# A change to a kernel

A Trainium2 kernel in Tile for eight cores. Each change is traced through the code before it is run; then its result is given, and at the end why.

## The inputs

From the reference program:

~~~python
D_MODEL = 1024
BATCH = 1
SEQ = 512
DEPTH = 2
N_MIXERS = 2
HEAD_SIZE = 64
N_HEADS = D_MODEL // HEAD_SIZE
DECAY_LORA = max(32, int(round(D_MODEL ** 0.5 * 1.8 / 32)) * 32)
AAA_LORA = max(32, int(round(D_MODEL ** 0.5 * 1.8 / 32)) * 32)
GATE_LORA = max(32, int(round(D_MODEL ** 0.8 * 0.6 / 32)) * 32)
D_FF = int(round(8 * D_MODEL / 3 / 256)) * 256
CONV_WIDTH = 31
N_RWKV = (DEPTH + 1) // 2
N_CONV = DEPTH // 2
RMS_EPS = 1e-6
LN_EPS = 1e-5
GN_EPS = 64e-5
L2_EPS = 1e-12
kernel_name = 'hybrid_rwkv7_conformer_macaron'
_first_inputs = setup_float32
_narrow_inputs = setup_float32
~~~

The reference program's inputs, by name, type and shape, before any split over the cores:

~~~text
x: bfloat16 [1, 512, 1024]
norm_gains: bfloat16 [2, 3, 1024]
ffn_w_gate: bfloat16 [2, 2, 1024, 2816]
ffn_w_up: bfloat16 [2, 2, 1024, 2816]
ffn_w_down: bfloat16 [2, 2, 2816, 1024]
rwkv_mu: bfloat16 [1, 6, 1024]
rwkv_w_rkv: bfloat16 [1, 3, 1024, 1024]
rwkv_w0: bfloat16 [1, 1024]
rwkv_w1: bfloat16 [1, 1024, 64]
rwkv_w2: bfloat16 [1, 64, 1024]
rwkv_a0: bfloat16 [1, 1024]
rwkv_a1: bfloat16 [1, 1024, 64]
rwkv_a2: bfloat16 [1, 64, 1024]
rwkv_g1: bfloat16 [1, 1024, 160]
rwkv_g2: bfloat16 [1, 160, 1024]
rwkv_k_k: bfloat16 [1, 1024]
rwkv_k_a: bfloat16 [1, 1024]
rwkv_r_k: bfloat16 [1, 16, 64]
rwkv_ln_gain: bfloat16 [1, 1024]
rwkv_ln_bias: bfloat16 [1, 1024]
rwkv_w_out: bfloat16 [1, 1024, 1024]
conv_w_in: bfloat16 [1, 1024, 2048]
conv_b_in: bfloat16 [1, 2048]
conv_dw: bfloat16 [1, 31, 1024]
conv_dw_b: bfloat16 [1, 1024]
conv_ln_gain: bfloat16 [1, 1024]
conv_ln_bias: bfloat16 [1, 1024]
conv_w_out: bfloat16 [1, 1024, 1024]
conv_b_out: bfloat16 [1, 1024]
final_norm: bfloat16 [1024]
~~~

## The kernel

This version passes the check below. Parts that the changes do not touch are left out, as marked.

~~~python
from contextlib import ExitStack
import numpy as np
from concourse import mybir
import concourse.bass as bass
BF = mybir.dt.bfloat16
F32 = mybir.dt.float32
ACT = mybir.ActivationFunctionType
OP = mybir.AluOpType
AX = ("core_a", "core_b", "hbm")
D = 1024
KT = 8
HT = 256
NQ = 2
F_LOC = 352
FT = [(0, 128), (128, 128), (256, 96)]
CDEC = float(np.exp(-0.5))
def input_shard_spec():
    return {
        "ffn_w_gate": (None, None, None, AX),
        "ffn_w_up": (None, None, None, AX),
        "ffn_w_down": (None, None, None, AX),
        "rwkv_w_rkv": (None, None, None, AX),
# ... lines 23 to 44 left out
def _consts():
    s = np.arange(64)
    strict = (s[None, :] > s[:, None]).astype(np.float32)
    incl = (s[None, :] >= s[:, None]).astype(np.float32)
    m_main = np.tile(np.concatenate([strict, incl], 1), (2, 1))
    m_b = np.tile(strict, (2, 1))
    m_a = np.tile(strict.T, (2, 1))
    blk = np.kron(np.eye(2, dtype=np.float32), np.ones((64, 64), np.float32))
    return np.concatenate([m_main, m_b, m_a, blk], 1)
def kernel(tc, ins, outs):
    nc = tc.nc
    with ExitStack() as es:
# ... lines 57 to 61 left out
        pA = es.enter_context(tc.psum_pool(name="pa", bufs=4))
        pS = es.enter_context(tc.psum_pool(name="ps", bufs=2))
        pC = es.enter_context(tc.psum_pool(name="pc", bufs=2))
        with tc.manual_schedule(engines={nc.gpsimd.engine, nc.tensor.engine}):
            _body(tc, nc, ins, outs, wp, tp, qp, fp, up, pA, pS, pC)
def _body(tc, nc, ins, outs, wp, tp, qp, fp, up, pA, pS, pC):
    V, S, G, PE = nc.vector, nc.scalar, nc.gpsimd, nc.tensor
    def wt(shape, dt, name):
        return wp.tile(shape, dt, name=name)
    def tt(shape, dt, tag):
        return tp.tile(shape, dt, tag=tag, name=tag)
    def t1(shape, dt, tag):
        return qp.tile(shape, dt, tag=tag, name=tag)
    def psA(shape, dt=F32):
        return pA.tile(shape, dt, tag="A", name="pA")
    def psS(shape, dt=F32):
        return pS.tile(shape, dt, tag="S", name="pS")
    def psC(shape, dt=F32):
        return pC.tile(shape, dt, tag="C", name="pC")
# ... lines 81 to 86 left out
    xn = up.tile([128, 4, D], BF, tag="xn", name="xn")
    wg, wu, wd = {}, {}, {}
    bg = []
    def back(ins_, lag=2):
        if len(bg) >= lag:
            tc.add_manual_dep(
                ins_.ins,
                bg[-lag].ins.name,
                mybir.DependencyInfo(mybir.DependencyClass.Sync, mybir.DependencyReason.DATA),
                reason="background loads run two at a time",
            )
        bg.append(ins_)
    def now(ins_):
        pass
    def load_gu(l, i, how, step=4):
        a = fp.tile([128, KT, F_LOC], BF, tag="wg", name=f"wg{l}{i}")
        b = fp.tile([128, KT, F_LOC], BF, tag="wu", name=f"wu{l}{i}")
        ga = ins["ffn_w_gate"][l, i].rearrange("(k p) f -> p k f", p=128)
        ua = ins["ffn_w_up"][l, i].rearrange("(k p) f -> p k f", p=128)
        for k in range(0, KT, step):
            how(nc.sync.dma_start(out=a[:, k : k + step, :], in_=ga[:, k : k + step, :]))
            how(nc.sync.dma_start(out=b[:, k : k + step, :], in_=ua[:, k : k + step, :]))
        wg[l, i], wu[l, i] = a, b
    def load_d(l, i, how):
        src = ins["ffn_w_down"][l, i].rearrange("(r f) c -> r f c", f=F_LOC)
        t = fp.tile([128, 8, 2, 128], BF, tag="wda", name=f"wda{l}{i}")
        for h in range(2):
            how(
                nc.sync.dma_start(
                    out=t[:, 4 * h : 4 * h + 4].rearrange("p r j c -> p r (j c)"),
                    in_=src[4 * h : 4 * h + 4, 0:256, :].rearrange("r (p j) c -> p r (j c)", j=2),
                )
            )
        t2 = fp.tile([96, 8, 128], BF, tag="wdb", name=f"wdb{l}{i}")
        how(nc.sync.dma_start(out=t2[:], in_=src[:, 256:352, :].rearrange("r p c -> p r c")))
        wd[l, i] = (t, t2)
# ... lines 123 to 150 left out
    def prow_load(name, ap, n):
        prm[name] = row[0]
        nc.sync.dma_start(out=prow[row[0] : row[0] + n, :], in_=ap)
        row[0] += n
# ... lines 155 to 166 left out
    prow_load(
        "cb_in",
        ins["conv_b_in"][0].rearrange("(two d) -> two d", two=2)[:, bass.ds(pid * 128, 128)],
        2,
    )
    NR = row[0]
# ... lines 173 to 185 left out
    def late():
        load_gu(1, 0, back, 2)
        load_d(1, 0, back)
        wci = wt([128, KT, 2, 128], BF, "wci")
        wci_src = ins["conv_w_in"][0].rearrange("(k p) (two c) -> p k two c", p=128, two=2)
        for two in range(2):
            back(nc.sync.dma_start(out=wci[:, :, two, :], in_=wci_src[:, :, two, bass.ds(pid * 128, 128)]))
        cwo = wt([128, KT, 128], BF, "cwo")
        back(nc.sync.dma_start(out=cwo[:], in_=ins["conv_w_out"][0].rearrange("(k p) c -> p k c", p=128)))
        return wci, cwo
    m_main = wt([128, 128], BF, "m_main")
    m_b = wt([128, 64], BF, "m_b")
# ... lines 198 to 209 left out
    d0 = wt([128, 4, 64], F32, "d0")
    prmT = wt([128, 64], F32, "prmT")
    muT = wt([128, 56], BF, "muT")
    gfull = wt([128, KT], F32, "gfull")
    def col(name, j=0):
        c = prm[name] + j
        return prmT[:, c : c + 1]
    XG = [[wt([128, KT, HT], BF, f"xg{b}{q}") for q in range(NQ)] for b in range(2)]
    HG = [[[wt([128, KT, HT], BF, f"hg{b}{q}{f}") for f in range(3)] for q in range(NQ)] for b in range(1)]
    SSG = [[wt([128, 8, 2], F32, f"ssg{b}{q}") for q in range(NQ)] for b in range(2)]
    LW = [wt([64, HT], BF, f"lw{q}") for q in range(NQ)]
    LA = [wt([64, HT], BF, f"la{q}") for q in range(NQ)]
    LG = [wt([80, 2, HT], BF, f"lg{q}") for q in range(NQ)]
    CSG = [wt([128, 8, 4], F32, f"csg{q}") for q in range(NQ)]
    FG = [wt([128, 2, 8, 128], BF, f"fg{q}") for q in range(NQ)]
    xr = [wt([128, HT], F32, f"xr{q}") for q in range(NQ)]
    shared = [t[:] for b in XG for t in b] + [t[:] for b in HG for q in b for t in q]
    shared += [t[:] for b in SSG for t in b] + [t[:] for l in (LW, LA, LG, CSG, FG) for t in l]
    NSEM = 60
    with tc.collective(replica_groups=[list(range(8))], shared_outs=shared, sems=NSEM) as cc:
        sem_i = [0]
        def send(pairs):
            sem = cc.sems[sem_i[0]]
            sem_i[0] += 1
            tot = 0
            for dst, src, pat, kw in pairs:
                tot += cc.remote_dma_broadcast_einops(dst, src, remote_sem=sem, repeat=pat, **kw)
            cc.wait_inc(sem, tot, acquire=[p[0] for p in pairs])
        AG = "R p f -> S p R f"
        def rsqrt_small(src, n, mul, eps, tag):
            a = tt([128, n], F32, tag + "a")
            V.tensor_scalar(a[:], src, mul, eps, OP.mult, OP.add)
            r = tt([128, n], F32, tag + "r")
            G.tensor_tensor(r[:], a[:], nhalf[:, 0:n], OP.pow)
            return r
        def bcast_tok(r, tag):
            dg = tt([128, HT], BF, tag + "d")
            for j in range(2):
                V.tensor_scalar(dg[:, j * 128 : (j + 1) * 128], ident[:], r[:, j : j + 1], None, OP.mult)
            p = psS([128, HT])
            PE.matmul(p[:], ones[:], dg[:], start=True, stop=True)
            o = tt([128, HT], BF, tag + "b")
            S.copy(o[:], p[:])
            return o
        def send_x(b, q, gcol):
            xg = tt([128, HT], BF, "xgs")
            V.tensor_scalar(xg[:], xr[q][:], gcol, None, OP.mult)
            send([(XG[b][q][:], xg[:], AG, {})])
        def square(q):
            sq = tt([128, HT], BF, "sq")
            S.activation(sq[:], xr[q][:], ACT.Square)
            return sq
        def send_ss(b, q, sq):
            p = psS([128, 2])
            for j in range(2):
                PE.matmul(p[:, j : j + 1], sq[:, j * 128 : (j + 1) * 128], ones[:, 0:1], start=True, stop=True)
            ss = tt([128, 2], F32, "ssl")
            V.tensor_copy(ss[:], p[:])
            send([(SSG[b][q][:], ss[:], AG, {})])
        def rstd(b, q):
            t = tt([128, 2], F32, "sst")
            V.tensor_reduce(t[:], SSG[b][q][:].rearrange("p r j -> p j r"), mybir.AxisListType.X, OP.add)
            return rsqrt_small(t[:], 2, 1.0 / D, 1e-6, "rs")
        FCOL = (slice(0, 256, 2), slice(1, 256, 2), slice(256, 352))
        def gate_act(f, p, rb):
            n = FT[f][1]
            s = tt([128, HT], BF, "gu_s")
            V.tensor_tensor(s[0:n], p[0:n], rb[0:n], OP.mult)
            sg = tt([128, HT], BF, "gu_g")
            S.activation(sg[0:n], s[0:n], ACT.Silu)
            return sg
        def gate_rs(f, sg, rb):
            n = FT[f][1]
            V.tensor_tensor(sg[0:n], sg[0:n], rb[0:n], OP.mult)
        def gu_out(q, f, p, sg):
            n = FT[f][1]
            h = tt([128, HT], BF, "gu_h%d" % f)
            V.tensor_tensor(h[0:n], p[0:n], sg[0:n], OP.mult)
            send([(HG[0][q][f][0:n], h[0:n], AG, {})])
        def gu_mm(ws, m, f, xg):
            n = FT[f][1]
            p = (psA if f < 2 else psC)([128, HT])
            for k in range(KT):
                PE.matmul(p[0:n], ws[m][:, k, FCOL[f]], xg[:, k, :], start=(k == 0), stop=(k == KT - 1))
            return p
        def gu(l, i, q, xg, get_rb, extra=None):
            ws = (wg[l, i], wu[l, i])
            pg0 = gu_mm(ws, 0, 0, xg)
            pu0 = gu_mm(ws, 1, 0, xg)
            pg1 = gu_mm(ws, 0, 1, xg)
            rb = get_rb()
            g0 = gate_act(0, pg0, rb)
            g1 = gate_act(1, pg1, rb)
            gate_rs(0, g0, rb)
            gu_out(q, 0, pu0, g0)
            gate_rs(1, g1, rb)
            pu1 = gu_mm(ws, 1, 1, xg)
            gu_out(q, 1, pu1, g1)
            yield 4.2, 0
            if extra:
                extra()
            pg2 = gu_mm(ws, 0, 2, xg)
            g2 = gate_act(2, pg2, rb)
            gate_rs(2, g2, rb)
            pu2 = gu_mm(ws, 1, 2, xg)
            gu_out(q, 2, pu2, g2)
            yield 2.1, 3.0
        rs1x = []
        def gu_first(xg):
            ws = (wg[0, 0], wu[0, 0])
            ps = [psA([128, 2, HT]) for _ in FT]
            for k in range(KT):
                for m in range(2):
                    for f, (o, n) in enumerate(FT):
                        PE.matmul(
                            ps[f][0:n, m, :],
                            ws[m][:, k, FCOL[f]],
                            xg[:, k, :],
                            start=(k == 0 and m == 0),
                            stop=(k == KT - 1),
                            skip_group_check=True,
                        )
                if k == 2:
                    ss0 = x_sq(0)
                if k == 6:
                    rb = x_rb(ss0)
            ss1 = x_sq(1)
            x_in(1)
            rs1x.append(rsqrt_small(ss1[:], 2, 1.0 / D, 1e-6, "rs"))
            gs = [gate_act(f, ps[f][:, 0, :], rb) for f in range(2)]
            for f in range(2):
                gate_rs(f, gs[f], rb)
                gu_out(0, f, ps[f][:, 1, :], gs[f])
            g = gate_act(2, ps[2][:, 0, :], rb)
            gate_rs(2, g, rb)
            gu_out(0, 2, ps[2][:, 1, :], g)
        def dn(l, i, q):
            p = psA([128, HT])
            da, db = wd[l, i]
            for f, (o, n) in enumerate(FT):
                for r in range(8):
                    PE.matmul(
                        p[:],
                        da[:, r, f, :] if f < 2 else db[:, r, :],
                        HG[0][q][f][0:n, r, :],
                        start=(f == 0 and r == 0),
                        stop=(f == 2 and r == 7),
                    )
            V.scalar_tensor_tensor(xr[q][:], p[:], 0.5, xr[q][:], OP.mult, OP.add)
        def ffn(l, i, q, b_in, b_out, gcol):
            def get_rb():
                return bcast_tok(rstd(b_in, q), "rb")
            yield from gu(l, i, q, XG[b_in][q], get_rb)
            if gcol is None:
                dn(l, i, q)
                return
            dn(l, i, q)
            send_x(b_out, q, gcol)
            sq = square(q)
            yield 3.15, 0.9
            send_ss(b_out, q, sq)
            yield 0.05, 2.3
        warm = psS([128, HT])
        for _ in range(28):
            PE.matmul(warm[:, 0:128], ident[:], ident[:], start=True, stop=True)
        dum = wt([128, 1], F32, "dum")
        S.activation(dum[:], onesf[:, 0:1], ACT.Silu)
        hw0 = wt([128, 1], F32, "hw0")
        ha0 = wt([128, 1], F32, "ha0")
        hbg = wt([128, 1], F32, "hbg")
        oka = wt([128, 1], F32, "oka")
        nkk = wt([128, 1], F32, "nkk")
        nka = wt([128, 1], F32, "nka")
        def x_in(q):
            for kb in range(2):
                p = psC([128, 4, HT], BF)
                for j in range(2):
                    for k in range(4):
                        kk = kb * 4 + k
                        PE.transpose(p[:, k, j * 128 : (j + 1) * 128], xn[:, 2 * q + j, kk * 128 : (kk + 1) * 128], ident[:])
                for k in range(4):
                    kk = kb * 4 + k
                    if kk < 5:
                        V.tensor_scalar(XG[0][q][:, kk, :], p[:, k, :], gfull[:, kk : kk + 1], None, OP.mult)
                    else:
                        S.activation(XG[0][q][:, kk, :], p[:, k, :], ACT.Copy, scale=gfull[:, kk : kk + 1])
        def x_sq(q):
            ss = tt([128, 2], F32, "ssl")
            for j in range(2):
                junk = t1([128, D], BF, "M%d" % q)
                S.activation(junk[:], xn[:, 2 * q + j, :], ACT.Square, accum_out=ss[:, j : j + 1])
            return ss
        def x_rb(ss):
            return bcast_tok(rsqrt_small(ss[:], 2, 1.0 / D, 1e-6, "rs"), "rb")
        def own_slab():
            for q in range(NQ):
                p = psS([128, HT], BF)
                for j in range(2):
                    PE.transpose(p[:, j * 128 : (j + 1) * 128], xs[:, 2 * q + j, :], ident[:])
                V.tensor_copy(xr[q][:], p[:])
            pp = psS([128, 64], BF)
            PE.transpose(pp[:, 0:NR], prow[0:NR, :], ident[0:NR, 0:NR])
            V.tensor_copy(prmT[:, 0:NR], pp[:, 0:NR])
            V.tensor_scalar(hw0[:], col("w0"), 0.5, None, OP.mult)
            V.tensor_scalar(ha0[:], col("a0"), 0.5, None, OP.mult)
            V.tensor_scalar(hbg[:], col("cb_in", 1), 0.5, None, OP.mult)
            V.tensor_scalar(oka[:], col("k_a"), -1.0, 1.0, OP.mult, OP.add)
            V.tensor_scalar(nkk[:], col("k_k"), -1.0, None, OP.mult)
            V.tensor_scalar(nka[:], col("k_a"), -1.0, None, OP.mult)
        mu3 = muT[:, 0:48].rearrange("p (i k) -> p i k", k=KT)
        wrkv2 = up.tile([128, 3, KT, 128], BF, tag="w2", name="wrkv2")
        def mix_lora_w():
            for (c0, c1), m in (((0, 32), 1), ((32, 64), 4), ((64, 96), 5)):
                V.tensor_tensor(
                    wl2[:, :, c0:c1], wl[:, :, c0:c1], mu3[:, m, :].unsqueeze(2).to_broadcast([128, KT, c1 - c0]), OP.mult
                )
            V.tensor_tensor(wl[:], wl[:], wl2[:], OP.subtract)
        def mix_rkv_w(i):
            m = (0, 2, 3)[i]
            for k in range(KT):
                V.tensor_scalar(wrkv2[:, i, k, :], wrkv[:, i, k, :], muF[:, m * KT + k : m * KT + k + 1], None, OP.mult)
            V.tensor_tensor(wrkv[:, i], wrkv[:, i], wrkv2[:, i], OP.subtract)
        def masks():
            V.tensor_copy(m_main[:], cstf[:, 0:128])
            V.tensor_copy(m_b[:], cstf[:, 128:192])
            V.tensor_copy(m_a[:], cstf[:, 192:256])
            V.tensor_copy(blk[:], cstf[:, 256:384])
            V.tensor_scalar(blkm[:], cstf[:, 256:384], 1.0 / 64, None, OP.mult)
            V.tensor_copy(bcol[:, 0:1], cstf[:, 256:257])
            V.tensor_copy(bcol[:, 1:2], cstf[:, 320:321])
            V.tensor_tensor(id2[:], ident[:, 0:64], ident[:, 64:128], OP.add)
            V.memset(d0[:], 1.0)
            V.memset(d0[:, :, 0:1], 0.0)
        muF = wt([128, 48], F32, "muF")
        id2 = wt([128, 64], BF, "id2")
        def start(q):
            if q == 0:
                pg = psS([128, 64], BF)
                PE.transpose(pg[:, 0:56], mrow[:], ident[0:56, 0:56])
                V.tensor_copy(gfull[:], pg[:, 48:56])
                V.tensor_copy(muT[:], pg[:, 0:56])
                V.tensor_copy(muF[:], pg[:, 0:48])
                x_in(0)
                gu_first(XG[0][0])
                mix_lora_w()
                yield 6.3, 7.5
            else:
                yield 0, 6.5
                yield from gu(0, 0, 1, XG[0][1], lambda: bcast_tok(rs1x[0], "rb"), own_slab)
                mix_rkv_w(1)
            dn(0, 0, q)
            sq = square(q)
            yield 3.15, 0.9
            send_ss(1, q, sq)
            send_x(1, q, col("ng", 1))
            if q == 0:
                S.activation(dum[:], onesf[:, 0:1], ACT.Exp)
            else:
                load_late()
                masks()
            done.add("start%d" % q)
            yield 0.05, 3.2
        HN = up.tile([128, KT, 2 + 512], BF, tag="xn", name="hn")
        st = [dict() for _ in range(NQ)]
        def mix(p, wa, wb, c0):
            for k in range(KT):
                PE.matmul(p, wa(k), HN[:, k, c0 : c0 + HT], start=(k == 0), stop=False)
            for k in range(KT):
                PE.matmul(p, wb(k), HN[:, k, c0 - 1 : c0 - 1 + HT], start=False, stop=(k == KT - 1))
        def lora(q):
            rb = bcast_tok(rstd(1, q), "rb")
            c0 = 2 + HT * q
            if q == 0:
                V.memset(HN[:, :, 0:2], 0.0)
            for kb in range(4):
                V.tensor_tensor(
                    HN[:, kb * 2 : kb * 2 + 2, c0 : c0 + HT],
                    XG[1][q][:, kb * 2 : kb * 2 + 2, :],
                    rb[:].unsqueeze(1).to_broadcast([128, 2, HT]),
                    OP.mult,
                )
            pl = psA([96, HT])
            mix(pl[:], lambda k: wl[:, k, :], lambda k: wl2[:, k, :], c0)
            lt = tt([96, HT], BF, "lt")
            S.activation(lt[0:8], pl[0:8], ACT.Tanh)
            V.tensor_copy(lt[32:40], pl[32:40])
            gt = tt([96, HT], BF, "gt")
            S.activation(gt[64:84], pl[64:84], ACT.Tanh, scale=0.5)
            V.tensor_scalar(lt[64:84], gt[64:84], 0.5, 0.5, OP.mult, OP.add)
            send([
                (LW[q][:], lt[0:8], "R p f -> S (R p) f", {}),
                (LA[q][:], lt[32:40], "R p f -> S (R p) f", {}),
                (LG[q][:], lt[64:84], "R (p j) f -> S (R p) j f", {"sizes": {"j": 2}}),
            ])
        def rkv(q, i, nm):
            d = st[q]
            c0 = 2 + HT * q
            p = psA([128, HT])
            mix(p[:], lambda k: wrkv[:, i, k, :], lambda k: wrkv2[:, i, k, :], c0)
            s = tt([128, HT], BF, nm + "_s")
            if nm == "k":
                k2 = tt([128, HT], BF, "k2")
                S.activation(k2[:], p[:], ACT.Square, scale=col("k_k"))
                kk = tt([128, HT], BF, "kk")
                V.tensor_scalar(kk[:], p[:], nkk[:], None, OP.mult)
                d["k2"], d["kk"] = k2, kk
            S.copy(s[:], p[:])
            d[nm] = s
        def expand_heads(r, tag):
            e = tt([128, 2, 2, 64], BF, tag + "e")
            V.tensor_copy(e[:], r[:].rearrange("p (j h) -> p j h", j=2).unsqueeze(3).to_broadcast([128, 2, 2, 64]))
            p = psS([128, HT])
            for j in range(2):
                PE.matmul(p[:, j * 128 : (j + 1) * 128], e[:, j], ident[:], start=True, stop=True)
            return p
        def tok_heads(sq, rhs, p=None, c=0):
            if p is None:
                p = psS([128, 4])
            for j in range(2):
                PE.matmul(p[:, c + 2 * j : c + 2 * j + 2], sq[:, j * 128 : (j + 1) * 128], rhs, start=True, stop=True)
            return p
        def kk_stat(q):
            d = st[q]
            pk = tok_heads(d["k2"], bcol[:])
            sk = tt([128, 4], F32, "sk")
            V.tensor_scalar(sk[:], pk[:], 1e-24, None, OP.max)
            rk = tt([128, 4], F32, "rk")
            G.tensor_tensor(rk[:], sk[:], nhalf[:, 0:4], OP.pow)
            d["rk"] = rk
        def kk_norm(q):
            d = st[q]
            pn = expand_heads(d["rk"], "kn")
            kn = tt([128, 4, 64], BF, "kn")
            V.tensor_tensor(kn[:].rearrange("p c t -> p (c t)"), d["kk"][:], pn[:], OP.mult)
            d["kn"] = kn
        def decay(q):
# ... lines 546 to 548 left out
            PE.matmul(pz[:, 1, :], a2t[:], LA[q][:], start=True, stop=True)
            th = tt([128, HT], F32, "th")
            S.activation(th[:], pz[:, 0, :], ACT.Tanh, bias=hw0[:], scale=0.5)
            lw = tt([128, HT], F32, "lw")
            V.tensor_scalar(lw[:], th[:], -0.5 * CDEC, -0.5 * CDEC, OP.mult, OP.add)
            ta = tt([128, HT], BF, "ta")
            S.activation(ta[:], pz[:, 1, :], ACT.Tanh, bias=ha0[:], scale=0.5)
            cl = tt([128, 4, 64], F32, "cl")
            V.tensor_tensor_scan(cl[:].rearrange("p c t -> p (c t)"), d0[:].rearrange("p c t -> p (c t)"), lw[:], 0.0, OP.mult, OP.add)
            P = tt([128, 4, 64], BF, "P")
            Pi = tt([128, 4, 64], BF, "Pi")
            PL = tt([128, 4], F32, "PL")
            S.activation(Pi[:], cl[:], ACT.Exp, scale=-1.0)
            S.activation(P[:], cl[:], ACT.Exp)
            S.activation(PL[:], cl[:, :, 63], ACT.Exp)
            na = tt([128, HT], BF, "a_s")
            V.tensor_scalar(na[:], ta[:], -0.5, -0.5, OP.mult, OP.add)
            kn = d["kn"]
            bb = tt([128, HT], BF, "bb")
            V.tensor_tensor(bb[:], kn[:].rearrange("p c t -> p (c t)"), na[:], OP.mult)
            km = tt([128, HT], BF, "km")
            V.tensor_scalar(km[:], na[:], nka[:], oka[:], OP.mult, OP.add)
            V.tensor_tensor(km[:], km[:], d["k"][:], OP.mult)
            BK = tt([128, 4, 2, 64], BF, "BK")
            V.tensor_tensor(BK[:, :, 0, :], bb[:].rearrange("p (c t) -> p c t", t=64), Pi[:], OP.mult)
            AR = tt([128, 4, 2, 64], BF, "AR")
            S.copy(AR[:, :, 0, 0:1], kn[:, :, 0:1])
            V.tensor_tensor(AR[:, :, 0, 1:64], kn[:, :, 1:64], P[:, :, 0:63], OP.mult)
            V.tensor_tensor(BK[:, :, 1, :], km[:].rearrange("p (c t) -> p c t", t=64), Pi[:], OP.mult)
# ... lines 578 to 580 left out
        def gate(q):
            d = st[q]
            pg = psS([128, HT])
            for j in range(2):
                PE.matmul(pg[:], g2t[:, j, :], LG[q][:, j, :], start=(j == 0), stop=(j == 1))
            g = tt([128, HT], BF, "g_s")
            S.copy(g[:], pg[:])
            gg = tt([128, HT], BF, "gg")
            V.tensor_scalar(gg[:], g[:], col("rln_g"), None, OP.mult)
            d["g"], d["gg"] = g, gg
        def late_b(q):
            d = st[q]
            BL = tt([128, 4, 128], BF, "BL")
            for c in range(4):
                V.tensor_scalar(
                    BL[:, c, :], d["BK"][:, c].rearrange("p b t -> p (b t)"), d["PL"][:, c : c + 1], None, OP.mult
                )
            d["BL"] = BL
        def bonus(q):
            d = st[q]
            rkm = tt([128, HT], BF, "rkm")
            V.scalar_tensor_tensor(rkm[:], d["r"][:], col("r_k"), d["km"][:], OP.mult, OP.mult)
            pb = psS([128, HT])
            PE.matmul(pb[:], blk[:], rkm[:], start=True, stop=True)
            bo = tt([128, HT], BF, "bo")
            V.tensor_tensor(bo[:], pb[:], d["v"][:], OP.mult)
            bg = tt([128, HT], BF, "bg")
            V.scalar_tensor_tensor(bg[:], bo[:], col("rln_b"), d["g"][:], OP.add, OP.mult)
            d["bg"] = bg
        def units():
            for c in range(4):
                for h in range(2):
                    yield c, h, 64 * h, 2 * c + h
        Sf = wt([128, 9, 64], F32, "Sf")
        Sb = wt([128, 9, 64], BF, "Sb")
        def rwkv(q):
            d = st[q]
            lora(q)
            if q == 0:
                mix_rkv_w(0)
            yield 2.2, 0
            rkv(q, 1, "k")
            if q == 0:
                mix_rkv_w(2)
            done.add("k%d" % q)
            yield 2.1, 0
            rkv(q, 0, "r")
            kk_stat(q)
            yield 2.1, 0
            rkv(q, 2, "v")
            kk_norm(q)
            yield 2.1, 0
            decay(q)
            yield 0.3, 3.2
            AR, BK, PL = d["AR"], d["BK"], d["PL"]
            M = t1([128, 2, 4, 128], BF, "M%d" % q)
            pab = psA([128, 2, 4, 64])
            for c, h, o, u in units():
                PE.matmul(pab[o : o + 64, 0, c, :], BK[o : o + 64, c, 0, :], AR[o : o + 64, c, 0, :], start=True, stop=True)
                PE.matmul(pab[o : o + 64, 1, c, :], AR[o : o + 64, c, 0, :], BK[o : o + 64, c, 0, :], start=True, stop=True)
            AB = tt([128, 2, 4, 64], BF, "AB%d" % q)
            V.tensor_tensor(AB[:, 0], pab[:, 0], m_b[:].unsqueeze(1).to_broadcast([128, 4, 64]), OP.mult)
            V.tensor_tensor(AB[:, 1], pab[:, 1], m_a[:].unsqueeze(1).to_broadcast([128, 4, 64]), OP.mult)
            R = tt([128, 4, 64], BF, "R%d" % q)
            V.tensor_tensor(R[:], AB[:, 0], id2[:].unsqueeze(1).to_broadcast([128, 4, 64]), OP.add)
            pt = psC([128, 4, 64], BF)
            pv = psC([128, 4, 128], BF)
            v4 = d["v"][:].rearrange("p (c t) -> p c t", t=64)
            for c in range(4):
# ... lines 650 to 652 left out
            X = t1([128, 4, 128], BF, "X%d" % q)
            UV = t1([128, 4, 2, 64], BF, "UV%d" % q)
            S.copy(UV[64:128].rearrange("p c h j -> p c (h j)"), pv[64:128])
            S.copy(X[:, :, 0:64], pt[:])
            yield 1.2, 0.3
            for hh in range(2):
                pm = psA([128, 4, 128])
                for c, h, o, u in units():
                    if h == hh:
# ... lines 662 to 667 left out
                        )
                V.tensor_tensor(M[:, hh], pm[:], m_main[:].unsqueeze(1).to_broadcast([128, 4, 128]), OP.mult)
            yield 0.7, 0.8
            def power(AB, lv):
                pn = psC([128, 2, 4, 64])
                for c, h, o, u in units():
                    PE.matmul(pn[o : o + 64, 1, c, :], AB[o : o + 64, 0, c, :], AB[o : o + 64, 1, c, :], start=True, stop=True)
                    if lv < 4:
                        PE.matmul(pn[o : o + 64, 0, c, :], AB[o : o + 64, 1, c, :], AB[o : o + 64, 0, c, :], start=True, stop=True)
                ABn = tt([128, 2, 4, 64], BF, "AB%d" % q)
                if lv < 4:
                    S.copy(ABn[:], pn[:])
                else:
                    S.copy(ABn[:, 1], pn[:, 1])
                return ABn
            def update(AB, R):
                px = psA([128, 4, 64])
                for c, h, o, u in units():
                    PE.matmul(px[o : o + 64, c, :], AB[o : o + 64, 1, c, :], R[o : o + 64, c, :], start=True, stop=True)
                Rn = tt([128, 4, 64], BF, "R%d" % q)
                V.tensor_tensor(Rn[:], px[:], R[:], OP.add)
                return Rn
            AB = power(AB, 0)
            pv = psA([128, 4, 64])
            for c, h, o, u in units():
                PE.matmul(pv[o : o + 64, c, :], M[64:128, h, c, 0:64], UV[64:128, c, h, :], start=True, stop=True)
            S.copy(X[:, :, 64:128], pv[:])
            yield 0.4, 0.7
            for lv in range(5):
                ABo = AB
                if lv < 4:
                    AB = power(ABo, lv + 1)
                R = update(ABo, R)
                if lv == 0:
                    late_b(q)
                if lv == 1:
                    BL = d["BL"]
                    BH = t1([128, 4, 2, 64], BF, "BH%d" % q)
                    pb = psC([128, 4, 128], BF)
                    for c in range(4):
                        PE.transpose(pb[:, c, :], BL[:, c, :], ident[:])
                    S.copy(BH[:].rearrange("p c h j -> p c (h j)"), pb[:])
                if lv == 2:
                    gate(q)
                    bonus(q)
                yield 0.5, 0.8
            W = t1([64, 2, 4, 64], BF, "W%d" % q)
            for hh in range(2):
                px = psA([64, 4, 128])
                for c, h, o, u in units():
                    if h == hh:
                        PE.matmul(px[:, c, :], R[o : o + 64, c, :], X[o : o + 64, c, :], start=True, stop=True)
                S.copy(W[:, hh], px[:, :, 0:64])
                V.tensor_copy(UV[0:64, :, hh, :], px[:, :, 64:128])
            yield 0.6, 0.8
            pG = psC([128, 4, 64])
            for c, h, o, u in units():
                PE.matmul(pG[o : o + 64, c, :], W[:, h, c, :], BH[0:64, c, h, :], start=True, stop=True)
            GT = t1([128, 4, 64], BF, "GT%d" % q)
            S.copy(GT[:], pG[:])
            pQ = psA([128, 4, 64])
            for c, h, o, u in units():
                PE.matmul(pQ[o : o + 64, c, :], W[:, h, c, :], M[0:64, h, c, 64:128], start=True, stop=True)
            Q = t1([128, 4, 64], BF, "Q%d" % q)
            V.tensor_tensor(Q[:], pQ[:], AR[:, :, 1, :], OP.add)
            yield 0.6, 0.5
            while q == 1 and "chain0" not in done:
                yield 0, 0.5
            pY = psA([128, 4, 64])
            for c in range(4):
# ... lines 738 to 749 left out
                else:
                    V.scalar_tensor_tensor(Sb[:, g + 1, :], Sf[:, g, :], PL[:, c : c + 1], pH[:], OP.mult, OP.add)
                    V.scalar_tensor_tensor(Sf[:, g + 1, :], Sf[:, g, :], PL[:, c : c + 1], pH[:], OP.mult, OP.add)
                for h in range(2):
                    o = 64 * h
                    PE.matmul(pY[o : o + 64, c, :], UV[:, c, h, :], M[:, h, c, 64:128], start=True, stop=(g == 0))
                    if g > 0:
                        PE.matmul(pY[o : o + 64, c, :], Sb[o : o + 64, g, :], Q[o : o + 64, c, :], start=False, stop=True)
            done.add("chain%d" % q)
            y = tt([128, HT], BF, "y")
            V.tensor_copy(y[:], pY[:].rearrange("p c t -> p (c t)"))
# ... lines 761 to 768 left out
            sv = tt([128, 4], F32, "sv")
            V.tensor_scalar(sv[:], pst[:, 4:8], 1.0 / 64, 64e-5, OP.mult, OP.add)
            V.tensor_tensor(mm[:], mm[:], mm[:], OP.mult)
            V.tensor_tensor(sv[:], sv[:], mm[:], OP.subtract)
# ... lines 773 to 777 left out
            yc = tt([128, HT], BF, "yc")
            V.tensor_tensor(yc[:], y[:], pm[:], OP.subtract)
            V.tensor_tensor(yc[:], yc[:], d["gg"][:], OP.mult)
            yield 0.4, 1.8
            pr = expand_heads(rv, "gn")
            yg = tt([128, HT], BF, "yg")
            V.tensor_tensor(yg[:], yc[:], pr[:], OP.mult)
            d["ygi"] = V.tensor_tensor(yg[:], yg[:], d["bg"][:], OP.add)
            send([(XG[0][q][:], yg[:], AG, {})])
            if q == 1:
                S.activation(dum[:], rv[:, 0:1], ACT.Silu)
            yield 0.3, 3.6
            p = psA([128, HT])
            for k in range(KT):
                PE.matmul(p[:], rwo[:, k, :], XG[0][q][:, k, :], start=(k == 0), stop=(k == KT - 1))
            V.tensor_tensor(xr[q][:], xr[q][:], p[:], OP.add)
            send_x(1, q, col("ng", 2))
            sq = square(q)
            yield 1.05, 0.9
            send_ss(1, q, sq)
            yield 0.05, 2.3
        dgs = up.tile([128, 31, 128], BF, tag="w2", name="dgs")
        HC = wt([128, 32 + 512], BF, "hc")
        def build_dgs(a, b):
            with tc.issue_after(st[1]["ygi"].ins):
              for j in range(a, b):
                V.tensor_scalar(dgs[:, j, :], ident[:], col("cdw", j), None, OP.mult)
        def conv(q):
            p = psC([128, 2, HT])
            for m in (1, 0):
                for k in range(KT):
                    PE.matmul(p[:, m, :], wci[:, k, m, :], XG[1][q][:, k, :], start=(k == 0), stop=(k == KT - 1))
            rb = bcast_tok(rstd(1, q), "rb")
            s = tt([128, 2, HT], BF, "gu_s")
            V.tensor_tensor(s[:], p[:], rb[:].unsqueeze(1).to_broadcast([128, 2, HT]), OP.mult)
            th = tt([128, HT], BF, "gu_g")
            S.activation(th[:], s[:, 1, :], ACT.Tanh, bias=hbg[:], scale=0.5)
            gt = tt([128, HT], BF, "gu_h")
            V.tensor_scalar(gt[:], th[:], 0.5, 0.5, OP.mult, OP.add)
            V.scalar_tensor_tensor(
                HC[:, 32 + HT * q : 32 + HT * (q + 1)], s[:, 0, :], col("cb_in", 0), gt[:], OP.add, OP.mult
            )
            yield 2.15, 2.2
            p = psA([128, HT])
            for j in range(31):
                o = 2 + j + HT * q
                PE.matmul(p[:], dgs[:, j, :], HC[:, o : o + HT], start=(j == 0), stop=(j == 30))
            y = tt([128, HT], F32, "th")
            V.tensor_scalar(y[:], p[:], col("cdw_b"), None, OP.add)
            y2 = tt([128, HT], F32, "lw")
            S.activation(y2[:], p[:], ACT.Square, bias=col("cdw_b"))
            yield 4.1, 0.6
            pst = psS([128, 4])
            for j in range(2):
                PE.matmul(pst[:, j : j + 1], y[:, j * 128 : (j + 1) * 128], onesd[:, 0:1], start=True, stop=True)
            for j in range(2):
                PE.matmul(pst[:, 2 + j : 3 + j], y2[:, j * 128 : (j + 1) * 128], onesd[:, 0:1], start=True, stop=True)
            cs = tt([128, 4], F32, "cs")
            V.tensor_copy(cs[:], pst[:])
            send([(CSG[q][:], cs[:], AG, {})])
            yield 0.5, 1.5
            mv = tt([128, 4], F32, "ct")
            V.tensor_reduce(mv[:], CSG[q][:].rearrange("p r j -> p j r"), mybir.AxisListType.X, OP.add)
            m2 = tt([128, 2], F32, "m2")
            V.tensor_tensor(m2[:], mv[:, 0:2], mv[:, 0:2], OP.mult)
            vv = tt([128, 2], F32, "vv")
            V.tensor_tensor(vv[:], mv[:, 2:4], m2[:], OP.subtract)
            V.tensor_scalar(vv[:], vv[:], 0.0, 1e-5, OP.max, OP.add)
            rr = tt([128, 4], F32, "rr")
            G.tensor_tensor(rr[:, 0:2], vv[:], nhalf[:, 0:2], OP.pow)
            V.scalar_tensor_tensor(rr[:, 2:4], mv[:, 0:2], -1.0, rr[:, 0:2], OP.mult, OP.mult)
            dg = t1([128, 4, 128], BF, "X%d" % q)
            for j in range(4):
                V.tensor_scalar(dg[:, j, :], ident[:], rr[:, j : j + 1], None, OP.mult)
            yield 0, 1.8
            pb = psC([128, 4, 128])
            PE.matmul(pb[:].rearrange("p a b -> p (a b)"), ones[:], dg[:].rearrange("p a b -> p (a b)"), start=True, stop=True)
            z = tt([128, HT], F32, "cl")
            V.tensor_tensor(z[:], y[:], pb[:, 0:2, :].rearrange("p a b -> p (a b)"), OP.mult)
            V.tensor_tensor(z[:], z[:], pb[:, 2:4, :].rearrange("p a b -> p (a b)"), OP.add)
            sl = tt([128, HT], BF, "yn")
            S.activation(sl[:], z[:], ACT.Silu, bias=col("cln_b"), scale=col("cln_g"))
            send([(XG[0][q][:], sl[:], AG, {})])
            yield 0.3, 4.2
            p = psA([128, HT])
            for k in range(KT):
                PE.matmul(p[:], cwo[:, k, :], XG[0][q][:, k, :], start=(k == 0), stop=(k == KT - 1))
            V.scalar_tensor_tensor(xr[q][:], p[:], col("cb_out"), xr[q][:], OP.add, OP.add)
            send_x(1, q, col("ng", 5))
            sq = square(q)
            yield 1.05, 0.9
            send_ss(1, q, sq)
            yield 0.05, 2.3
        def final(q):
            xf = tt([128, HT], BF, "xgs")
            V.tensor_scalar(xf[:], xr[q][:], col("fin"), None, OP.mult)
            sq = square(q)
            yield 3.15, 0.9
            send_ss(0, q, sq)
            p = psS([128, 2, 128], BF)
            for j in range(2):
                PE.transpose(p[:, j, :], xf[:, j * 128 : (j + 1) * 128], ident[:])
            fo = tt([128, 2, 128], BF, "fo")
            V.tensor_copy(fo[:], p[:])
            send([(FG[q][:], fo[:], "R p j c -> S p j R c", {})])
            yield 0.2, 3.4
            r = rstd(0, q)
            V.tensor_scalar(FG[q][:, 0], FG[q][:, 0], r[:, 0:1], None, OP.mult)
            S.activation(FG[q][:, 1], FG[q][:, 1], ACT.Copy, scale=r[:, 1:2])
            for j in range(2):
                nc.sync.dma_start(
                    out=outs[0][0, q * HT + j * 128 : q * HT + (j + 1) * 128, :],
                    in_=FG[q][:, j].rearrange("p r c -> p (r c)"),
                )
        wci, cwo = None, None
        done = set()
        def half(q):
            nonlocal wci, cwo
            yield from start(q)
            yield from rwkv(q)
            if q == 1:
                build_dgs(0, 16)
            yield from ffn(0, 1, q, 1, 0, col("ng", 3))
            if q == 1:
                build_dgs(16, 31)
                load_gu(1, 1, back, 2)
                load_d(1, 1, back)
                V.memset(HC[:, 0:32], 0.0)
            yield from ffn(1, 0, q, 0, 1, col("ng", 4))
            yield from conv(q)
            done.add("conv%d" % q)
            yield from ffn(1, 1, q, 1, 1, None)
            yield from final(q)
        def load_late():
            nonlocal wci, cwo
            wci, cwo = late()
        t = [0.0, 0.05]
        pe = 0.0
        gens = [half(0), half(1)]
        prog = [0.0, 0.0]
        region = ExitStack()
        region.enter_context(tc.manual_schedule(engines={nc.vector.engine, nc.scalar.engine}))
        while gens[0] or gens[1]:
            if "start0" in done and "start1" in done and "k0" in done:
                region.close()
            live = [q for q in range(2) if gens[q]]
            lag = "conv0" in done
            q = min(live, key=lambda i: (max(t[i], pe), prog[i] if lag else i))
            try:
                work, lat = next(gens[q])
# ... lines 928 to 936 left out
~~~

## The check

Each version is built for the chip and then run in the instruction-level simulator with its race detector on. The run must end, and the outputs must be finite and agree with the reference within bounds. A version can fail by a data race, a semaphore race, a deadlock, NaN or inf, wrong values, a read of memory that it has not written, or a refusal by the build. The simulator fills memory that was never written with NaN and refuses most reads of bytes that still belong to an earlier tile. Tile gives a tile its slot at its first write; tiles of one tag take their slots in the order in which the code first writes them, while other ready work may be reordered; a deadlock over slots is found when the kernel is built. The race detector takes semaphore waits and drains, with what follows from them, as order. Queue order serves between TensorE's matmuls and transposes, except in the row-tile case below; on another engine it does not order a compute instruction's write after an earlier compute instruction's read, whatever the distance. It also counts as data races, when nothing orders them, two engines on one PSUM bank and 32-partition quadrant, reads included; two matmuls from different row tiles of one tiling mode into one bank and quadrant; and two Pool instructions in which different Q7 cores both read or both write the same 16 partitions, the cores being counted from each operand's start partition. A wait on an engine's compute instruction covers its earlier compute instructions. Most reads of SBUF or PSUM bytes last written under another tensor's name are refused, padding included.

## Change 1, to the kernel above

~~~diff
--- before.py
+++ after.py
@@ -294,8 +294,13 @@
             return p
         def gu(l, i, q, xg, get_rb, extra=None):
             ws = (wg[l, i], wu[l, i])
+            while lock[0] not in (None, q):
+                yield 0, 0.3
+            lock[0] = q
             pg0 = gu_mm(ws, 0, 0, xg)
             pu0 = gu_mm(ws, 1, 0, xg)
+            yield 2.1, 0
+            lock[0] = None
             pg1 = gu_mm(ws, 0, 1, xg)
             rb = get_rb()
             g0 = gate_act(0, pg0, rb)
@@ -305,7 +310,7 @@
             gate_rs(1, g1, rb)
             pu1 = gu_mm(ws, 1, 1, xg)
             gu_out(q, 1, pu1, g1)
-            yield 4.2, 0
+            yield 2.1, 0
             if extra:
                 extra()
             pg2 = gu_mm(ws, 0, 2, xg)
@@ -355,20 +360,25 @@
                         start=(f == 0 and r == 0),
                         stop=(f == 2 and r == 7),
                     )
+                if f < 2:
+                    yield 1.05, 0
             V.scalar_tensor_tensor(xr[q][:], p[:], 0.5, xr[q][:], OP.mult, OP.add)
+        rs = [None, None]
+        def norm(b, q):
+            rs[q] = rstd(b, q)
         def ffn(l, i, q, b_in, b_out, gcol):
-            def get_rb():
-                return bcast_tok(rstd(b_in, q), "rb")
-            yield from gu(l, i, q, XG[b_in][q], get_rb)
+            yield from gu(l, i, q, XG[b_in][q], lambda: bcast_tok(rs[q], "rb"))
+            yield from dn(l, i, q)
             if gcol is None:
-                dn(l, i, q)
                 return
-            dn(l, i, q)
             send_x(b_out, q, gcol)
             sq = square(q)
-            yield 3.15, 0.9
+            yield 1.05, 0.9
             send_ss(b_out, q, sq)
-            yield 0.05, 2.3
+            yield 0.05, 1.9
+            norm(b_out, q)
+            yield 0, 0.3
+        lock = [None]
         warm = psS([128, HT])
         for _ in range(28):
             PE.matmul(warm[:, 0:128], ident[:], ident[:], start=True, stop=True)
@@ -406,10 +416,10 @@
                 p = psS([128, HT], BF)
                 for j in range(2):
                     PE.transpose(p[:, j * 128 : (j + 1) * 128], xs[:, 2 * q + j, :], ident[:])
-                V.tensor_copy(xr[q][:], p[:])
+                S.copy(xr[q][:], p[:])
             pp = psS([128, 64], BF)
             PE.transpose(pp[:, 0:NR], prow[0:NR, :], ident[0:NR, 0:NR])
-            V.tensor_copy(prmT[:, 0:NR], pp[:, 0:NR])
+            S.copy(prmT[:, 0:NR], pp[:, 0:NR])
             V.tensor_scalar(hw0[:], col("w0"), 0.5, None, OP.mult)
             V.tensor_scalar(ha0[:], col("a0"), 0.5, None, OP.mult)
             V.tensor_scalar(hbg[:], col("cb_in", 1), 0.5, None, OP.mult)
@@ -451,15 +461,16 @@
                 V.tensor_copy(muF[:], pg[:, 0:48])
                 x_in(0)
                 gu_first(XG[0][0])
-                mix_lora_w()
                 yield 6.3, 7.5
             else:
-                yield 0, 6.5
-                yield from gu(0, 0, 1, XG[0][1], lambda: bcast_tok(rs1x[0], "rb"), own_slab)
+                yield 0, 6.4
+                yield from gu(0, 0, 1, XG[0][1], lambda: bcast_tok(rs1x[0], "rb"))
+                own_slab()
+                mix_lora_w()
                 mix_rkv_w(1)
-            dn(0, 0, q)
+            yield from dn(0, 0, q)
             sq = square(q)
-            yield 3.15, 0.9
+            yield 1.05, 0.9
             send_ss(1, q, sq)
             send_x(1, q, col("ng", 1))
             if q == 0:
@@ -468,7 +479,9 @@
                 load_late()
                 masks()
             done.add("start%d" % q)
-            yield 0.05, 3.2
+            yield 0.05, 1.2
+            norm(1, q)
+            yield 0, 1.6
         HN = up.tile([128, KT, 2 + 512], BF, tag="xn", name="hn")
         st = [dict() for _ in range(NQ)]
         def mix(p, wa, wb, c0):
@@ -476,8 +489,8 @@
                 PE.matmul(p, wa(k), HN[:, k, c0 : c0 + HT], start=(k == 0), stop=False)
             for k in range(KT):
                 PE.matmul(p, wb(k), HN[:, k, c0 - 1 : c0 - 1 + HT], start=False, stop=(k == KT - 1))
-        def lora(q):
-            rb = bcast_tok(rstd(1, q), "rb")
+        def hn(q):
+            rb = bcast_tok(rs[q], "rb")
             c0 = 2 + HT * q
             if q == 0:
                 V.memset(HN[:, :, 0:2], 0.0)
@@ -488,6 +501,8 @@
                     rb[:].unsqueeze(1).to_broadcast([128, 2, HT]),
                     OP.mult,
                 )
+        def lora(q):
+            c0 = 2 + HT * q
             pl = psA([96, HT])
             mix(pl[:], lambda k: wl[:, k, :], lambda k: wl2[:, k, :], c0)
             lt = tt([96, HT], BF, "lt")
@@ -615,13 +630,15 @@
         Sb = wt([128, 9, 64], BF, "Sb")
         def rwkv(q):
             d = st[q]
-            lora(q)
+            hn(q)
+            yield 0.1, 1.0
             if q == 0:
                 mix_rkv_w(0)
-            yield 2.2, 0
-            rkv(q, 1, "k")
+            lora(q)
+            yield 2.1, 0
             if q == 0:
                 mix_rkv_w(2)
+            rkv(q, 1, "k")
             done.add("k%d" % q)
             yield 2.1, 0
             rkv(q, 0, "r")
@@ -795,7 +812,9 @@
             sq = square(q)
             yield 1.05, 0.9
             send_ss(1, q, sq)
-            yield 0.05, 2.3
+            yield 0.05, 1.9
+            norm(1, q)
+            yield 0, 0.3
         dgs = up.tile([128, 31, 128], BF, tag="w2", name="dgs")
         HC = wt([128, 32 + 512], BF, "hc")
         def build_dgs(a, b):
@@ -803,19 +822,23 @@
               for j in range(a, b):
                 V.tensor_scalar(dgs[:, j, :], ident[:], col("cdw", j), None, OP.mult)
         def conv(q):
-            p = psC([128, 2, HT])
+            ps = []
             for m in (1, 0):
+                p = psC([128, HT])
                 for k in range(KT):
-                    PE.matmul(p[:, m, :], wci[:, k, m, :], XG[1][q][:, k, :], start=(k == 0), stop=(k == KT - 1))
-            rb = bcast_tok(rstd(1, q), "rb")
-            s = tt([128, 2, HT], BF, "gu_s")
-            V.tensor_tensor(s[:], p[:], rb[:].unsqueeze(1).to_broadcast([128, 2, HT]), OP.mult)
+                    PE.matmul(p[:], wci[:, k, m, :], XG[1][q][:, k, :], start=(k == 0), stop=(k == KT - 1))
+                ps.append(p)
+            rb = bcast_tok(rs[q], "rb")
+            sg = tt([128, HT], BF, "gu_s")
+            V.tensor_tensor(sg[:], ps[0][:], rb[:], OP.mult)
             th = tt([128, HT], BF, "gu_g")
-            S.activation(th[:], s[:, 1, :], ACT.Tanh, bias=hbg[:], scale=0.5)
-            gt = tt([128, HT], BF, "gu_h")
+            S.activation(th[:], sg[:], ACT.Tanh, bias=hbg[:], scale=0.5)
+            sa = tt([128, HT], BF, "gu_h0")
+            V.tensor_tensor(sa[:], ps[1][:], rb[:], OP.mult)
+            gt = tt([128, HT], BF, "gu_h1")
             V.tensor_scalar(gt[:], th[:], 0.5, 0.5, OP.mult, OP.add)
             V.scalar_tensor_tensor(
-                HC[:, 32 + HT * q : 32 + HT * (q + 1)], s[:, 0, :], col("cb_in", 0), gt[:], OP.add, OP.mult
+                HC[:, 32 + HT * q : 32 + HT * (q + 1)], sa[:], col("cb_in", 0), gt[:], OP.add, OP.mult
             )
             yield 2.15, 2.2
             p = psA([128, HT])
@@ -867,12 +890,14 @@
             sq = square(q)
             yield 1.05, 0.9
             send_ss(1, q, sq)
-            yield 0.05, 2.3
+            yield 0.05, 1.9
+            norm(1, q)
+            yield 0, 0.3
         def final(q):
             xf = tt([128, HT], BF, "xgs")
             V.tensor_scalar(xf[:], xr[q][:], col("fin"), None, OP.mult)
             sq = square(q)
-            yield 3.15, 0.9
+            yield 1.05, 0.9
             send_ss(0, q, sq)
             p = psS([128, 2, 128], BF)
             for j in range(2):
~~~

### Trace

1. The diff, hunk by hunk.
 - `gu`: a spin on `lock[0]`, then a new yield after `pg0`/`pu0` (two tag "A" banks held across it).
 - `gu`: the second yield drops from 4.2 to 2.1.
 - `dn` becomes a generator, with a yield after f=0 and f=1 while `p` holds an "A" bank; `rs`/`norm` hold the rstd result; `ffn` uses them; `lock` is created.
 - `own_slab`: three PSUM evacuations move from V to S (`xr[0]`, `xr[1]`, `prmT`).
 - `start`: `mix_lora_w` leaves q=0; `own_slab` is no longer `extra` but a call after `gu` for q=1; 6.5 becomes 6.4; `norm` is added.
 - `lora` splits into `hn` and `lora`; `rwkv` is reordered to match.
 - `conv`: one "C" tile [128,2,HT] becomes two [128,HT]; tags `gu_h0`/`gu_h1` replace `gu_h`.
 - Latencies change after `send_ss`, and `norm` is added there.

2. Lock. `lock = [None]` is bound in `_body` before any generator runs, so the closure finds it. The holder resumes after `yield 2.1, 0` and clears it at once. A spinner yields `0, 0.3`, which after enough spins puts it later than a holder with latency 0. Can both wait? The holder never waits on the other generator between set and clear. No cycle.

3. "A" banks, bufs=4. With `gu` of one half paused it holds `pg0` and `pu0`, and a paused `dn` of the other half holds one. `pg1` is the fourth. `pu1` is the fifth: it needs `pg0` freed by `gate_act(0, pg0, rb)`, whose `rb` comes from a tag "S" matmul issued before `pu1` on TensorE. `pg0` therefore frees without anything behind `pu1`. The lock prevents a second pair of held tiles. While `dn(q=1)` is paused, `rwkv(0)` takes "A" tiles one after another, each read out by V or S, so three banks remain to be cycled from the free slots. The first `gu(…,1)` follows `gu_first`, whose three tiles are all read by V and S instructions already traced. No deadlock over slots appears.

4. `conv` banks. Two "C" tiles of 1 KiB fit the two bufs, both read before the next yield. `ps[0]` is m=1 (the gate, with `hbg`) and `ps[1]` is m=0 (with `cb_in` 0), matching the old `s[:, 1]` and `s[:, 0]`. `gu_h0` and `gu_h1` exist already as [128, HT] BF. Values agree.

5. S instead of V in `own_slab`. ScalarE may read bf16 PSUM, and the Trainium skill, "PSUM — Partial Sum Buffer", allows any dtype on a read at an element-aligned address; the outputs are SBUF tiles. Legal.

6. `rs[q]` writers. `norm(1, q)` is called after `send_ss(1, q, sq)` in `start`, in the `rwkv` tail, in `conv` and in `ffn`, so each `rs[q]` consumer has the most recent statistic; `final` still calls `rstd(0, q)`. The small tile stays live over a 0.3 or 1.6 yield, and before `gu` reads it over the new `yield 2.1, 0` as well; its pool's buf count is in left-out lines, so nothing is claimed there.

7. Who writes `xr[0]` before it is read? The only first writer is `own_slab`: `S.copy(xr[q][:], p[:])`, for both q. The first reader is the end of `dn(0, 0, 0)`: `V.scalar_tensor_tensor(xr[q][:], p[:], 0.5, xr[q][:], …)`. These lie in different generators, with no `done` flag between them, so the order in which the loop resumes the halves decides.

8. Running the loop. The key is `max(t[i], pe)`, then `i` while "conv0" is not done, so ties go to q=0. The update of `t` and `pe` is in the left-out lines (928 to 936). The passing version constrains them: there `own_slab` sat right after `yield 4.2, 0` and had to come before q=0's `dn`. One update meeting that is `pe += work; t[q] = pe + lat`; another advances `t[1]` alone on a zero-work yield.
 - First update, new code: q=0 yields 6.3, 7.5: pe=6.3, t0=13.8. q=1 yields 0, 6.4: t1=12.7. `gu` yields 2.1, 0 twice: pe=8.4, then 10.5, with t1 equal to pe. Then `yield 2.1, 3.0`: pe=12.6, t1=15.6.
 - t0=13.8 is lower: q=0 runs f=0, pe=13.65; its key is lower again: f=1, pe=14.7; lower again: f=2 and the V instruction on `xr[0]`. q=1 is still parked at 15.6.
 - Second update: t1=6.45, 8.55, 10.65, then pe=12.75 and t1=15.75. q=0: f=0 at 13.8, pe=14.85; f=1, pe=15.9; now both keys are 15.9, and the tie goes to i=0, so f=2 and the V instruction run first again.
 - The plain update `pe = max(pe, t)+work` gives q=0 the tie after the first `gu` yield, which is earlier still.

9. Why the move matters: previously `extra()` ran before the last `yield 2.1, 3.0`; now `own_slab()` follows `yield from gu(...)`, so it waits out that 3.0, while the split `dn` of q=0 has latency 0 at both of its yields. Total work of q=0 before the read is 2.1, less than the 3.0 plus its lead in every case tried.

10. Consequence. The V instruction on `xr[0]` is traced with no earlier writer of that tile, so Tile has no dependency to add, and V is under `manual_schedule` at this point. The bytes of `xr[0]` are never-written SBUF, filled with NaN. `square(0)` then uses them. Later `own_slab` would also overwrite `xr[0]`, discarding the FFN result. `send_x(1, 0, col("ng", 1))` comes one yield (0.9 latency) later, by which time q=1 has probably run, so `prmT` is the lesser suspicion.

11. `mix_lora_w` beside `lora(0)`. `wl2` is now written by q=1 right after `own_slab`, while q=0 still has its `1.05, 0.9`, `0.05, 1.2`, `0, 1.6` and `0.1, 1.0` yields to pass before `lora(0)`. That order appears safe.

12. Weighing. The lock, bank counts, `conv` and S copies hold. The fault met first is the read of `xr[0]` by q=0's `dn` before `own_slab` is traced. It rests on a resumption order that is partly in left-out lines, but the printed key and each update tried lead to it. The forecast is a read of never-written memory, with NaN as the same fault seen later.

Verdict before the run: it reads memory that it has not written, or goes out of bounds (chance of passing: 14 in 100).

### Result

The version read memory that it had not written, or went out of bounds.

~~~text
concourse.bass_interp.WorkerFailure: Worker process crashed during simulation: 1 (exit code 1), 3 (exit code 1), 4 (exit code 1), 5 (exit code 1), 8 (exit code 1)
Worker 1 raised RuntimeError: Attempt to read data for sbuf tensor xr0_245 (id: 65) accessed memory that's uninitialized
(The other workers' errors are in this exception's `raised`, and on stderr.)
~~~

## Trying a fix

Steps 7 to 10 already found this fault: the printed error, `sbuf tensor xr0_245` on Worker 1, is `xr[0]` in `dn(0, 0, 0)`. A repair must trace `own_slab` before whichever half first enters `dn`, whatever the loop's resumption order; a once-only call there needs no wait.

~~~diff
--- before.py
+++ after.py
@@ -466,7 +466,9 @@
                 yield 0, 6.4
                 yield from gu(0, 0, 1, XG[0][1], lambda: bcast_tok(rs1x[0], "rb"))
-                own_slab()
                 mix_lora_w()
                 mix_rkv_w(1)
+            if "slab" not in done:
+                done.add("slab")
+                own_slab()
             yield from dn(0, 0, q)
             sq = square(q)
~~~

Whichever half arrives first now traces the writes of both `xr` tiles and `prmT` before its own `dn`, so `xr[0]`, `xr[1]` and `col` have a writer first. `own_slab` takes only tag "S" banks, each read at once, so the two paused "A" banks of `gu` are unaffected. The remaining risk is a second fault hidden so far, in the order of `mix_lora_w` before `lora(0)` or in the unprinted buffer counts behind `rs`. Both look less likely than a pass. Chance of passing: 77 in 100.

The patched version read memory that it had not written, or went out of bounds.

~~~text
concourse.bass_interp.WorkerFailure: Worker process crashed during simulation: 1 (exit code 1), 2 (exit code 1), 3 (exit code 1), 4 (exit code 1), 5 (exit code 1), 6 (exit code 1), 7 (exit code 1), 8 (exit code 1)
Worker 1 raised RuntimeError: Attempt to read data for sbuf tensor hc_294 (id: 81) accessed memory that's partially uninitialized
(The other workers' errors are in this exception's `raised`, and on stderr.)
~~~

### A second try, on top of the first

The first fault is gone: `xr0_245` is no longer named, and another fault that it hid shows. `hc_294` is `HC`. `conv(0)` writes columns 32 to 287, but its 31 taps start at `2 + j` and read from column 2. Columns 0 to 31 come only from the `V.memset` that `half(1)` traces after `ffn(0, 1, 1)`. No flag orders the halves there, and ties go to half 0; the added yields in `gu` and `dn` likely let half 0 reach the taps first. `build_dgs(16, 31)` stands beside that memset, so taps 16 to 30 share the slip. The repair has to trace both before the taps: the memset inside `conv(0)`, and all 31 diagonals right after `rwkv(1)`, where `ygi` exists. This keeps every yield and the resumption order.

~~~diff
--- before.py
+++ after.py
@@ -825,4 +825,6 @@
                 V.tensor_scalar(dgs[:, j, :], ident[:], col("cdw", j), None, OP.mult)
         def conv(q):
+            if q == 0:
+                V.memset(HC[:, 0:32], 0.0)
             ps = []
             for m in (1, 0):
@@ -924,11 +926,9 @@
             yield from rwkv(q)
             if q == 1:
-                build_dgs(0, 16)
+                build_dgs(0, 31)
             yield from ffn(0, 1, q, 1, 0, col("ng", 3))
             if q == 1:
-                build_dgs(16, 31)
                 load_gu(1, 1, back, 2)
                 load_d(1, 1, back)
-                V.memset(HC[:, 0:32], 0.0)
             yield from ffn(1, 0, q, 0, 1, col("ng", 4))
             yield from conv(q)
~~~

`conv(0)` now writes its own padding, so columns 2 to 31 have a writer in every resumption order. All of `dgs` is traced a whole `ffn` earlier than its second part was, and no yield changes. What stays unproven is that `half(1)` leaves `rwkv(1)` before the taps of `conv(0)`; the message naming `HC` and not `dgs` favours it. Faults later in the run may still be hidden, among them races from the changed order. A pass is somewhat likelier than not. Chance of passing: 66 in 100.

The patched version passed the check.

The run confirms that both faults are gone; the patched version was not run on a chip. The patch cures them, giving up only the split of the `dgs` build around `ffn(0, 1, 1)`. No flag orders `build_dgs(0, 31)` before `conv(0)`, `mix_lora_w` before `lora(0)` or `load_gu(1, 1, back, 2)` before `ffn(1, 1, 0, …)`; those orders rest on the loop's update in the left-out lines.

## Why change 1 failed

The rule comes from the code and the messages: dependencies follow the order in which the code is traced, and bytes must be written before they are read. Earlier, the yield before `extra()` had latency 0, so q=1 got there before q=0's 7.5 ended. The padding of `HC` likewise had only the order of resumption to protect it.

By the code a chip would be harmed: q=0 would add to stale SBUF, and the later `S.copy` would overwrite the FFN result.

The trace in hindsight. The forecast was right for the first fault; steps 7 and 10, with the first two updates of step 8, decided it. Step 9 is false: "less than the 3.0 plus its lead in every case tried". In the second update q=0 goes from 13.8 to 15.9, past 15.75, and wins only by the tie. Step 8's "plain update" fails its own constraint: in the passing code it gives 12.8 + 4.2 = 17.0, a tie that runs `dn` before `extra()`. Step 3's "all read by V and S instructions" is false: V alone reads those three tiles. Step 6's "`norm(1, q)` is called" in `ffn` is false: it is `norm(b_out, q)`, with 0 in the first `ffn`. Step 8 rests on the left-out update, and step 10's "probably" is a guess. Step 12's statement that `conv` holds covers only the banks and values of step 4: the trace did not ask whether q=1's `build_dgs` and `HC` memset come before `conv(0)`. The second run showed that the memset did not; the patched version moves both.

To carry over. When a change moves a shared tile's first write past a yield, or adds yields to either generator between that write and its first read in the other, find the flag that fixes the order in which they are traced, or let the reader's own generator make the write if it is not yet made; where nothing fixes it, the order rests on the modelled latencies in the loop key and holds only until an edit shifts them. Check every tile that one generator writes for the other, since the first fault can hide the next.
